# A change to a kernel

A Trainium2 kernel in raw Bass. Each change is traced through the code before it is run; then its result is given, and at the end why.

## The inputs

From the reference program:

~~~python
D_MODEL = 1024
BATCH = 1
SEQ = 512
DEPTH = 2
N_MIXERS = 2
N_POOL_LAYERS = (DEPTH + N_MIXERS - 1) // N_MIXERS
N_MLA_LAYERS = DEPTH // N_MIXERS
EXPAND = 2
POOL_WIDTH = EXPAND * D_MODEL
POOL_WINDOWS = (2, 4, 8, 16)
N_POOL_GROUPS = len(POOL_WINDOWS)
POOL_GROUP = POOL_WIDTH // N_POOL_GROUPS
N_HEADS = 16
QK_NOPE_DIM = 128
QK_ROPE_DIM = 64
QK_HEAD_DIM = QK_NOPE_DIM + QK_ROPE_DIM
V_HEAD_DIM = 128
Q_LORA_RANK = 384
KV_LORA_RANK = 256
MLA_WIDTH = N_HEADS * V_HEAD_DIM
MLA_IN_WIDTH = Q_LORA_RANK + KV_LORA_RANK + QK_ROPE_DIM + MLA_WIDTH
ROPE_THETA = 10000.0
Q_BLOCK = 128
EPS = 1e-6
DEPTH_2 = 1
CHUNK = 64
SGU_CHUNK = 128
HEAD_DIM = 64
D_ATTN = D_MODEL // 2
N_ATTN_HEADS = D_ATTN // HEAD_DIM
D_SGU = D_MODEL // 2
SGU_GROUP_DIM = 64
N_SGU_GROUPS = D_SGU // SGU_GROUP_DIM
D_MIX = D_ATTN + D_SGU
D_IN = 3 * D_ATTN + N_ATTN_HEADS + 2 * D_SGU
D_FF = -(-8 * D_MODEL // (3 * 256)) * 256
_drawn_inputs = setup_inputs
def setup_inputs(seed=0):
    out = dict(first_inputs(seed))
    for name, value in second_inputs(seed + 1).items():
        if name != "x":
            out[name + "_2"] = value
    return out
def setup_inputs(seed=0):
    import zlib
    import numpy as np
    out = dict(_drawn_inputs(seed))
    spreads = {}
    factors = {'pool_norm': 3.101,
     'pool_scale': 4.881,
     'mla_norm': 8.0,
     'mla_q_norm': 8.0,
     'mla_kv_norm': 8.0,
     'sgu_ln_g_2': 5.489,
     'sgu_ln_b_2': 32.084}
    for name, (base, spread) in spreads.items():
        noise = np.random.default_rng([zlib.crc32(name.encode()), seed]).standard_normal(out[name].shape)
        drawn = base * np.exp(spread * noise) if base else spread * noise
        out[name] = __import__('jax').numpy.asarray(drawn.astype(out[name].dtype))
    for name, factor in factors.items():
        out[name] = (out[name] * factor).astype(out[name].dtype)
    return out
~~~

## The kernel

This version passes the check below. Parts that the changes do not touch are left out, as marked.

~~~python
from contextlib import ExitStack
import numpy as np
import concourse.bass as bass
from concourse import mybir
P = 128
S = 512
NB = S // P
D = 1024
DC = D // P
POOL_W = 2048
WINDOWS = (2, 4, 8, 16)
PAD = max(WINDOWS)
PC = POOL_W // P
PG = PC // len(WINDOWS)
POOL_ORDER = [PG * (len(WINDOWS) - 1 - n % len(WINDOWS)) + n // len(WINDOWS) for n in range(PC)]
HEADS, NOPE, ROPE, VD = 16, 128, 64, 128
HALF = ROPE // 2
QC, KC = 384 // P, 256 // P
LC = QC + KC
MLA_SCALE = float(NOPE + ROPE) ** -0.5
GH = P // HALF
GROUPS = HEADS // GH
FOX_HEADS, FOX_D = 8, 64
FOX_PAIRS = FOX_HEADS // 2
D_ATTN = FOX_HEADS * FOX_D
SGU_G, SGU_D = 8, 64
D_SGU = SGU_G * SGU_D
AC = D_ATTN // P
SC = D_SGU // P
SGU_HALF = 64
# ... lines 31 to 36 stand in the diff
COLUMN = [sum(S - P * c for c in range(b)) for b in range(NB + 1)]
SCORE_BANK = (0, 0, 1, 2)
SCORE_AT = (0, P, 0, 0)
# ... lines 40 to 42 left out
COLUMN_SIZES = (("pool_norm", DC), ("pool_scale", PC), ("mla_norm", DC), ("q_norm", QC), ("kv_norm", KC),
                ("final_norm", DC), ("mix_norm", DC), ("out_norm", DC), ("ffn_norm", DC),
# ... lines 45 to 52 stand in the diff
MIX = (("q", 0), ("k", 0), ("z", 0), ("z", 1), ("v", 0), ("v", 1), ("v", 2), ("v", 3), ("q", 1), ("k", 1),
       ("q", 2), ("k", 2), ("z", 2), ("z", 3), ("q", 3), ("k", 3), ("z", 4), ("z", 5), ("z", 6), ("z", 7))
MIXED = {unit: TILE["mix"] + i for i, unit in enumerate(MIX)}
QUARTER = D_SGU // 2
GATED = QUARTER + FOX_HEADS
WIDE = 4 * GATED
WIDE_TILES = (MIXED["z", 0], MIXED["z", 1])
# ... lines 60 to 64 left out
RING = 4
RAW = 2
HALF_D = D // 2
AHEAD = RING - 1
GROUP_TILES = ((("k", 0), ("rope", 0), ("rope", 1)), (("k", 1), ("q", 0), ("q", 1)), (("k", 2), ("q", 2)),
               (("k", 3), ("q", 3)), tuple(("v", b) for b in range(NB)))
UNITS = [(kind, g, j) for g in range(GROUPS) for tile in GROUP_TILES for kind, j in tile]
# ... lines 72 to 83 stand in the diff
    turn_1, turns = max(1, -(-first // RING)), (n - tail) // RING
    done = min(turn_1 * RING, n)
    for unit in range(first, done):
        yield 0, unit
    if turns > turn_1 + 1:
        with engine.Fori(turn_1, turns) as turn:
            for j in range(RING):
                yield turn, j
        done = turns * RING
    for unit in range(done, n):
        yield 0, unit
def starts(turn, j, n):
    return isinstance(turn, int) and j < n
class NormSemaphores:
    def __init__(self, sem, stage, before, chunks, common):
        self.before, self.chunks = before, chunks
        self.mean, self.prepared, self.inv, self.xg_hi, self.xg_lo = common
        self.x_ready = sem(f"{stage}_x_ready") if stage != "pool" else None
        self.squared = sem(f"{stage}_squared")
        self.summed = sem(f"{stage}_summed")
class HeadSemaphores:
    def __init__(self, sem, kind):
        self.scores = sem(f"{kind}_scores")
        self.peaks = sem(f"{kind}_peaks")
        self.exped = sem(f"{kind}_exped")
        self.transposed = sem(f"{kind}_transposed")
        self.prob_t_hi = sem(f"{kind}_prob_t_hi")
# ... lines 111 to 117 stand in the diff
    X = mybir.AxisListType.X
    ctx = ExitStack()
    with ctx:
        def sem(name):
            return ctx.enter_context(nc.semaphore(name))
        def sb(name, shape, dtype=f32):
            return ctx.enter_context(nc.sbuf_tensor(name, shape, dtype))
        def place(kib, name, shape, dtype=f32):
            with ExitStack() as s:
                if kib:
                    s.enter_context(nc.sbuf_tensor(f"below_{name}", [P, int(kib * 256)], f32))
                return s.enter_context(nc.sbuf_tensor(name, shape, dtype))
        def plain(ap):
            return ap.bitcast(f32)
# ... lines 132 to 141 left out
        ones = sb("ones", [P, P])
        inv = sb("inv", [P, S])
# ... lines 144 to 146 left out
        inv_sum = sb("inv_sum", [P, 2, NB])
# ... lines 148 to 165 left out
        y_hi = place(48, "y_hi", [P, PC, S], f32r)
        y_lo = place(16, "y_lo", [P, PC, S], f32r)
# ... lines 168 to 170 left out
        cos, sin = place(153, "cos", [P, S]), place(155, "sin", [P, S])
        lat = place(126, "lat", [P, LC, S])
        mla_xg_hi, mla_xg_lo = (place(80 + 16 * i, f"mla_xg_{i}", [P, DC, S], f32r) for i in range(2))
# ... lines 174 to 176 left out
        lat_sq, lat_sqsum = place(112, "lat_sq", [P, LC, S]), place(122, "lat_sqsum", [P, 2, S])
        v_hi, v_lo = (place(76 + 8 * i, f"v_{i}", [P, NB, S], f32r) for i in range(2))
# ... lines 179 to 188 stand in the diff
        fv_hi, fv_lo = (place(48 + 8 * i, f"fv_{i}", [P, NB, D_ATTN], f32r) for i in range(2))
        c_parts = place(64, "c_parts", [FOX_HEADS, 4, S], f32r)
# ... lines 191 to 215 left out
        bank = [ctx.enter_context(nc.psum_tensor(f"bank{b}", [P, S], f32)) for b in range(8)]
        MEAN_BANK = 7
        def col(name, k=0):
            at = COLUMNS[name] + k
            return cols[:, at:at + 1]
        tile_loaded = [sem(f"tile_loaded_{i}") for i in range(RAW)]
        tile_hi, tile_lo, tile_used = sem("tile_hi"), sem("tile_lo"), sem("tile_used")
# ... lines 223 to 226 left out
        norm = {n: NormSemaphores(sem, n, before, DC * i, common)
# ... lines 228 to 235 left out
        y_hi_done, y_lo_done = sem("y_hi_done"), sem("y_lo_done")
        chunk_done = sem("chunk_done")
        pos_in, angle_ready, table_done = sem("pos_in"), sem("angle_ready"), sem("table_done")
        mla_evac, lat_squared, lat_summed = sem("mla_evac"), sem("lat_squared"), sem("lat_summed")
        lat_mean, lat_prepared, lat_inv = sem("lat_mean"), sem("lat_prepared"), sem("lat_inv")
        lat_ready, lat_hi_done, lat_lo_done = sem("lat_ready"), sem("lat_hi_done"), sem("lat_lo_done")
        rope_k_summed = sem("rope_k_summed")
# ... lines 243 to 250 stand in the diff
        inv_t_sum, inv_t_ready = sem("inv_t_sum"), sem("inv_t_ready")
        v_summed, fv_hi_done, fv_lo_done = sem("v_summed"), sem("fv_hi_done"), sem("fv_lo_done")
# ... lines 253 to 274 left out
        def wait_unit(engine, u):
            if ends_tile(u):
# ... lines 277 to 282 stand in the diff
            b, half = divmod(i, 2)
# ... lines 284 to 288 left out
        def _(sp):
            sp.dma_start(raw[:, 0, 0:D], stream[0]).then_inc(tile_loaded[0], 16)
            for i in range(4):
                sp.dma_start(x[:, 2 * i:2 * i + 2, :], x_in[:, 2 * i:2 * i + 2, :]).then_inc(x_loaded[i], 16)
            sp.dma_start(raw[:, 1, 0:D], stream[1]).then_inc(tile_loaded[1], 16)
            def load(turn, j):
                if not starts(turn, j, RAW):
                    sp.wait_ge(tile_lo, turn * RING + (j - RAW + 1))
                    if isinstance(turn, int) and j in WIDE_TILES:
                        sp.dma_start(raw[:, j % RAW, :], stream_wide[j - WIDE_TILES[0]]).then_inc(tile_loaded[j % RAW], 16)
                    else:
                        sp.dma_start(raw[:, j % RAW, 0:D], stream[turn * RING + j]).then_inc(tile_loaded[j % RAW], 16)
            def rope_rows(g, part, halves):
                if part == 0:
                    sp.wait_ge(turned_hi_done, 2 * g + 2)
                else:
                    sp.wait_ge(turned_lo_done, 2 * g + 2)
                for i in halves:
                    source, at = (turned_hi, turned_lo)[part], HALF * (2 * part + i)
# ... lines 308 to 321 stand in the diff
                if h == 0:
                    sp.wait_ge(c_ready, 1)
                    sp.wait_ge(stacked_ones, 1)
                if h >= 2:
                    sp.wait_ge(fox.scores, 3 * (h - 1))
                for at, which, source in ((0, 0, fq_hi), (FOX_D, 0, fq_lo), (0, 1, fq_hi), (0, 2, fk_hi), (FOX_D, 2, fk_hi),
                                          (0, 3, fk_lo)):
# ... lines 329 to 335 stand in the diff
                load(0, TILE["mix"] + i)
                for h in heads_after.get(i, ()):
                    stack_head(h)
            sp.wait_ge(fox.scores, 3 * FOX_HEADS)
            sp.dma_start(x[:], spill).then_inc(x_back, 16)
# ... lines 341 to 344 left out
            sp.wait_ge(stored, 16 * 2 * NB)
        @block.gpsimd
        def _(pool):
# ... lines 348 to 357 left out
            def low_tiles(n, first=0):
                for turn, j in sweep(pool, n, first=first):
                    pool.wait_ge(tile_hi, turn * RING + (j + 1))
# ... lines 361 to 371 stand in the diff
            for step, blocks in enumerate(((0, 1), (2, 3), (0, 1, 2, 3))):
                for b in blocks:
                    if step < 2:
# ... lines 375 to 379 left out
                        pool.tensor_tensor(zv[:, b, :], zv[:, b, :], ln_b[:], ALU.add).then_inc(zvn_ready, 1)
# ... lines 381 to 384 left out
                    low_tiles(TILE["mix"] + i + 1, first=TILE["mix"] + i)
            low_tiles(N_TILES, first=TILE["mix"] + 24)
        @block.scalar
        def _(act):
            own = [0]
            def settle(instruction):
                own[0] += 1
                instruction.then_inc(asteps, 1)
                act.wait_ge(asteps, own[0])
            def split_tile(stage, turn, j):
                t = TILE[stage] + j + AHEAD
                if isinstance(turn, int) and t >= N_TILES:
                    return
                act.wait_ge(tile_loaded[t % RAW], turn * (16 * RING // RAW) + 16 * (t // RAW + 1))
                if not starts(turn, t, RING):
                    act.wait_ge(tile_used, turn * RING + (t - RING + 1))
                width = WIDE if isinstance(turn, int) and t in WIDE_TILES else D
                act.activation(w_hi[:, t % RING, 0:width], raw[:, t % RAW, 0:width], ACT.Copy).then_inc(tile_hi, 1)
# ... lines 403 to 414 left out
            split_tile("pool_u", 0, -3)
# ... lines 416 to 420 left out
            split_tile("pool_u", 0, -2)
# ... lines 422 to 426 left out
                    split_tile("pool_u", 0, -1)
            for n in range(PC):
                split_tile("pool_u", 0, n)
# ... lines 430 to 435 left out
                split_tile("pool_z", 0, n)
# ... lines 437 to 459 left out
                split_tile("pool_group", 0, n)
# ... lines 461 to 465 left out
            out_stage("pool_out", lambda k: norm_in_chunk(norm["mla"], k, mla_xg_hi, mla_sq, mla_sqsum, lambda c: col("mla_norm", c)))
            def unit_high(u):
# ... lines 468 to 473 stand in the diff
            def prepare_tile(g, i):
# ... lines 475 to 481 stand in the diff
            def prepare(g, j):
                for i in (j,) if j < GH - 1 else (j, GH):
                    prepare_tile(g, i)
            def turn_split(g):
                act.wait_ge(turned, 2 * g + 2)
                if g:
                    act.wait_ge(rope_q_in, 256 * g)
# ... lines 489 to 500 stand in the diff
                if u == LC + 1:
# ... lines 502 to 505 left out
                    act.activation(rope_k_hi[:], bank[5][:], ACT.Copy).then_inc(rope_k_hi_done, 1)
                if u == LC + 3:
                    for i in range(LC):
                        act.wait_ge(lat_ready, i + 1)
                        act.activation(lat_hi[:, i, :], lat[:, i, :], ACT.Copy).then_inc(lat_hi_done, 1)
                if u > LC + 1:
                    n = u - LC - 2
                    act.wait_ge(mla_evac, LC + 1 + n + 1)
# ... lines 514 to 521 stand in the diff
                    if b == 0 and h:
                        act.wait_ge(s.transposed, NB * h)
# ... lines 524 to 527 left out
            def normalise_last(h, target, before=0):
                b = NB - 1
                act.wait_ge(sum_inverted, before + h + 1)
                act.activation(target[:, ROW[b]:ROW[b + 1]], target[:, ROW[b]:ROW[b + 1]], ACT.Copy,
                               scale=inv_sum[:, h % 2, b:b + 1]).then_inc(probs, 1)
            def transposed_high(s, h, target, blocks=range(NB)):
                if h:
                    act.wait_ge(s.weighted, h)
                for b in blocks:
                    act.wait_ge(s.transposed, NB * h + b + 1)
                    act.activation(target[:, COLUMN[b]:COLUMN[b + 1]], bank[3 + b % 2][:, 0:S - P * b],
                                   ACT.Copy).then_inc(s.prob_t_hi, 1)
# ... lines 540 to 544 left out
            for h in range(HEADS):
                g, j = h // GH + 1, h % GH
                transposed_high(mla, h, prob_t_hi)
                if h + 1 < HEADS:
# ... lines 549 to 560 stand in the diff
            for k in range(14, PC):
                y_high(k, PC)
            n = norm["mix"]
            def mix_norm_chunk(k):
                act.wait_ge(n.x_ready, k + 1)
                act.activation(mix_xg_hi[:, k, :], x[:, k, :], ACT.Copy, scale=gain12[:, k:k + 1]).then_inc(n.xg_hi, 1)
# ... lines 567 to 577 left out
                split_tile("mix", 0, i - AHEAD)
# ... lines 579 to 687 left out
            def act_high(turn, n):
                index = turn * 2 + n
# ... lines 690 to 724 left out
        def _(dve):
            own = [0]
            def settle(instruction):
                own[0] += 1
                instruction.then_inc(steps, 1)
                dve.wait_ge(steps, own[0])
# ... lines 731 to 734 left out
            def sum_chunk(n, k, pairs):
                if k:
# ... lines 737 to 739 left out
                    for total, square in pairs:
                        dve.tensor_tensor(total, total, square(k), ALU.add).then_inc(n.summed, 1)
# ... lines 742 to 744 left out
            def norm_mean(n, b, source_scale=1.0 / D):
                dve.wait_ge(n.mean, n.before + 1)
                settle(dve.tensor_scalar(mean_sq[:], b[:], source_scale, EPS, ALU.mult, ALU.add))
# ... lines 748 to 754 stand in the diff
                    if k < DC:
                        take_bank(stage, n, k)
                    if k:
                        norm_chunk(n, k - 1, xg_hi, xg_lo, gain, [(sqsum[:], lambda c: sq[:, c % 2, :])])
# ... lines 759 to 798 left out
                dve.wait_ge(tile_used, TILE["pool_u"] + c + 1)
# ... lines 800 to 814 left out
                dve.wait_ge(tile_used, TILE["pool_z"] + c + 1)
# ... lines 816 to 824 left out
                    dve.wait_ge(tile_used, TILE["pool_group"] + c // 2 + 1)
# ... lines 826 to 836 left out
            def unit_low(u):
                kind, g, j = u
                hi, lo = {"k": (k_hi, k_lo), "q": (q_hi, q_lo), "v": (v_hi, v_lo)}[kind]
                dve.wait_ge(unit_hi, hi_units(u))
                dve.tensor_tensor(lo[:, j, :], bank[UNIT_BANK[UNIT[u]]][:], plain(hi[:, j, :]), ALU.subtract).then_inc(unit_evac, 1)
            def turn_half(g, j):
                u = ("rope", g, j)
                source = bank[UNIT_BANK[UNIT[u]]][:]
                wait_unit(dve, u)
                if j == 0:
                    if g:
                        dve.wait_ge(turned_lo_done, 2 * g)
                        dve.wait_ge(turned_hi_done, 2 * g)
                    settle(dve.tensor_tensor(turned_1[:], source, cos[:], ALU.mult))
                    dve.tensor_tensor(turned_2[:], source, sin[:], ALU.mult).then_inc(unit_evac, 1)
                else:
                    settle(dve.tensor_tensor(rope_t[:], source, sin[:], ALU.mult))
# ... lines 854 to 860 stand in the diff
                    dve.wait_ge(turned_hi_done, 2 * g + i + 1)
                    dve.tensor_tensor(turned_lo[:, i, :], t[:], plain(turned_hi[:, i, :]), ALU.subtract).then_inc(turned_lo_done, 1)
            def prepare_tile(g, i):
                for kind, k in GROUP_TILES[i]:
                    if kind == "rope":
# ... lines 866 to 872 stand in the diff
                source = bank[u % 4][:]
                if u < LC:
                    dve.tensor_tensor(lat[:, u, :], source, inv[:], ALU.mult).then_inc(mla_evac, 1)
                elif u == LC:
                    dve.wait_ge(table_done, 2)
                    dve.tensor_tensor(rope_a[0:ROPE, :], bank[u % 4][0:ROPE, :], cos[0:ROPE, :], ALU.mult)
                    dve.scalar_tensor_tensor(rope_a[ROPE:P, :], bank[u % 4][ROPE:P, :], col("rope_sign")[ROPE:P, :],
                                             sin[ROPE:P, :], ALU.mult, ALU.mult).then_inc(mla_evac, 1)
                    dve.wait_ge(mla_evac, LC + 1)
                    dve.tensor_tensor(rope_a[:], rope_a[:], inv[:], ALU.mult).then_inc(rope_k_ready, 1)
# ... lines 883 to 911 left out
            def peaks(s, h, scale, banks):
                for i in banks:
                    blocks = ((0, 1), (2,), (3,))[i]
                    dve.wait_ge(s.scores, 3 * h + i + 1)
                    if h >= 2:
                        dve.wait_ge(s.exped, NB * (h - 1))
                    for b in blocks:
                        target = bank[i][:, SCORE_AT[b]:SCORE_AT[b] + P * (b + 1)]
                        t = dve.tensor_tensor_reduce(out=target, in0=target, in1=mask[:, S - P * (b + 1):], scale=-scale, scalar=LARGEST,
                                                     op0=ALU.add, op1=ALU.min, accum_out=neg_peak[:, h % 2, b:b + 1])
                    t.then_inc(s.peaks, 1)
            def normalise(s, h, prob, before=0):
                dve.wait_ge(s.exped, NB * (h + 1))
                dve.reciprocal(inv_sum[:, h % 2, :], row_sum[:, h % 2, :]).then_inc(sum_inverted, 1)
                dve.wait_ge(sum_inverted, before + h + 1)
# ... lines 927 to 929 left out
            def transposed_low(s, h, hi, lo, blocks):
                for b in blocks:
                    dve.wait_ge(s.prob_t_hi, NB * h + b + 1)
# ... lines 933 to 938 stand in the diff
                prepare_tile(0, j)
            peaks(mla, 0, MLA_SCALE, (0, 1, 2))
            normalise(mla, 0, prob)
            prepare_tile(0, GH)
            for h in range(HEADS):
# ... lines 944 to 961 stand in the diff
            for k in range(DC + 1):
                if k < DC:
                    take_bank("mla_out", n, k)
                if k:
                    norm_chunk(n, k - 1, mix_xg_hi, mix_xg_lo, lambda c: gain12[:, c:c + 1], pairs)
            dve.wait_ge(n.mean, n.before + 1)
            settle(dve.tensor_scalar(mean_sq[:], bank[6][:], 1.0 / D, EPS, ALU.mult, ALU.add))
            dve.reciprocal(mean_sq[:], mean_sq[:]).then_inc(n.prepared, 1)
            dve.wait_ge(n.inv, n.before + 1)
            dve.wait_ge(n.mean, n.before + 2)
# ... lines 972 to 1031 left out
            def gate_groups(groups):
                dve.wait_ge(z_gelu, 2)
                for g in groups:
                    dve.wait_ge(sgu_mixed, g // 2 * 2 + 2)
                    mine = zu[:, :, SGU_D * g:SGU_D * (g + 1)]
                    at = NB * SGU_D * (g % 2)
# ... lines 1038 to 1130 left out
            def act_low(turn, n):
                index = turn * 2 + n
# ... lines 1133 to 1167 left out
        def _(pe):
            def three(target, a_hi, a_lo, b_hi, b_lo, start, stop):
                pe.matmul(target, a_hi, b_hi, start=start, stop=False)
                pe.matmul(target, a_hi, b_lo, start=False, stop=False)
                return pe.matmul(target, a_lo, b_hi, start=False, stop=stop)
            def wblock(t, i, width=P):
                return w_hi[:, t % RING, width * i:width * (i + 1)], w_lo[:, t % RING, width * i:width * (i + 1)]
            def wait_tile(turn, t):
                pe.wait_ge(tile_lo, turn * RING + (t + 1))
            def projection(stage, turn, j, b, xg_hi, xg_lo, first=None):
                t = TILE[stage] + j
                wait_tile(turn, t)
                for k in range(DC):
                    if first is not None:
                        pe.wait_ge(first.xg_lo, first.chunks + k + 1)
                    last = three(b[:], *wblock(t, k), xg_hi[:, k, :], xg_lo[:, k, :], k == 0, k == DC - 1)
                last.then_inc(tile_used, 1)
# ... lines 1185 to 1200 stand in the diff
                    pe.wait_ge(in_evac, turn * RING + (j - 3))
                projection("pool_u", turn, j, bank[j % 4], pool_xg_hi, pool_xg_lo, n if starts(turn, j, 1) else None)
# ... lines 1203 to 1205 left out
            for turn, j in sweep(pe, PC):
                pe.wait_ge(in_evac, turn * RING + (PC + j - 3))
                projection("pool_z", turn, j, bank[j % 4], pool_xg_hi, pool_xg_lo)
            for i in range(PC * PG // 8):
# ... lines 1210 to 1213 left out
                for half in range(2):
# ... lines 1215 to 1219 left out
                    for k in range(PG):
                        last = three(bank[c % 4][:], *wblock(t, PG * half + k), pooled_hi[:, PG * group + k, :],
                                     pooled_lo[:, PG * group + k, :], k == 0, k == PG - 1)
                    last.then_inc(tile_used if half else half_tile, 1)
            out_product("pool_out", 0)
            def unit(u):
# ... lines 1226 to 1235 stand in the diff
                if kind == "v":
                    for c in range(KC):
                        hi, lo = wblock(t, c, S)
                        a = slice(P * j, P * (j + 1))
                        last = three(b[:], lat_hi[:, QC + c, a], lat_lo[:, QC + c, a], hi, lo, c == 0, c == KC - 1)
                else:
                    first, chunks, base = QC if kind == "k" else 0, CHUNKS_OF[kind], unit_place(kind, j)[1]
                    for c in range(chunks):
                        last = three(b[:], *wblock(t, base + c), lat_hi[:, first + c, :], lat_lo[:, first + c, :],
                                     c == 0, c == chunks - 1)
                last.then_inc(tile_used if ends_tile(u) else unit_done, 1)
            def prepare_tile(g, i):
                for kind, k in GROUP_TILES[i]:
# ... lines 1249 to 1255 stand in the diff
                    pe.wait_ge(mla_evac, u - 3)
                if u == EARLY:
                    pe.wait_ge(lat_lo_done, LC)
# ... lines 1259 to 1263 left out
                if u == LC + 1:
                    pe.wait_ge(rope_k_ready, 1)
                    pe.matmul(bank[5][:], fold[:], rope_a[:], start=True, stop=True).then_inc(rope_k_summed, 1)
                    for i in range(2):
# ... lines 1268 to 1274 stand in the diff
                    i, at, n = SCORE_BANK[b], SCORE_AT[b], P * (b + 1)
                    if h and b != 1:
                        pe.wait_ge(mla.exped, NB * (h - 1) + (2, 3, 4)[i])
                    target = bank[i][:, at:at + n]
                    a = slice(P * b, P * (b + 1))
                    three(target, q_hi[:, j, a], q_lo[:, j, a], k_hi[:, j, 0:n], k_lo[:, j, 0:n], True, False)
                    pe.matmul(target, rope_q[:, g % 2, j, a], rope_k_hi[:, 0:n], start=False, stop=False)
                    last = pe.matmul(target, rope_q[:, g % 2, j, a], rope_k_lo[:, 0:n], start=False, stop=True)
                    if b:
                        last.then_inc(mla.scores, 1)
# ... lines 1285 to 1293 left out
            def weigh_mla(h):
# ... lines 1295 to 1301 stand in the diff
                    r = slice(COLUMN[b], COLUMN[b + 1])
                    last = three(bank[5][:, P * b:S], v_hi[:, b, a], v_lo[:, b, a], prob_t_hi[:, r], prob_t_lo[:, r],
                                 b == 0, b == NB - 1)
                last.then_inc(mla.weighted, 1)
# ... lines 1306 to 1325 stand in the diff
            def sgu_tile(i, blocks=range(NB)):
                t = MIXED["z", i]
                wait_tile(0, t)
                for b in blocks:
# ... lines 1330 to 1334 left out
                    at = QUARTER * (b % 2)
# ... lines 1336 to 1380 left out
            def sgu_mix(groups):
                for g in groups:
# ... lines 1383 to 1388 left out
                    at = NB * SGU_D * (g % 2)
                    three(bank[SGU_BANK[g // 2]][:, at:at + NB * SGU_D].rearrange("p (b d) -> p b d", b=NB), ws_hi[:, w],
                          ws_lo[:, w], zvn_hi[:, :, c], zvn_lo[:, :, c], True, True).then_inc(sgu_mixed, 1)
            def scores_fox(h, banks):
                slot, tail = stacked[:, h % 2], FOX_D + 4
                pe.wait_ge(head_stacked[h % 2], 8 * 16 * (h // 2 + 1))
                for i in banks:
                    blocks = ((0, 1), (2,), (3,))[i]
# ... lines 1397 to 1540 left out
def kernel(x, positions, pool_norm, pool_w_in, pool_w_group, pool_scale, pool_w_out, mla_norm, mla_w_in,
# ... lines 1542 to 1554 left out
    stream = np.zeros((N_TILES, P, 8 * P), np.float32)
# ... lines 1556 to 1559 left out
    def outputs(tile, w, at=0):
        for k in range(w.shape[0] // P):
            put(tile, at + P * k, rows(w, k))
# ... lines 1563 to 1568 left out
    for name, w in (("pool_out", pool_w_out), ("mla_out", mla_w_out)):
        chunks = w.shape[0] // P
# ... lines 1571 to 1575 left out
    for n in range(LC):
        outputs(t + n, mla_w_in[:, P * n:P * (n + 1)])
    half_1 = mla_w_in[:, LC * P:LC * P + HALF]
    half_2 = mla_w_in[:, LC * P + HALF:LC * P + ROPE]
# ... lines 1580 to 1586 stand in the diff
        group = slice(GH * g, GH * (g + 1))
        for tile in GROUP_TILES[:GH]:
            for kind, j in tile:
# ... lines 1590 to 1599 left out
        for i, kind in enumerate(("q", "k")):
# ... lines 1601 to 1603 left out
    stream_wide = np.zeros((len(WIDE_TILES), P, WIDE), np.float32)
    for c in range(4):
        at = gates + FOX_HEADS + (D_SGU if c < 2 else 0) + QUARTER * (c % 2)
        for k in range(DC):
            part = rows(w_in, k)[:, at:at + QUARTER]
# ... lines 1609 to 1626 left out
    columns = np.concatenate([as_columns(v) for v in (
        pool_norm, pool_scale, mla_norm, mla_q_norm, mla_kv_norm, final_norm, mix_norm, out_norm, ffn_norm,
        b_s, np.tile(inv_freq, GH), sign)], axis=1)
    counts = np.tile((1.0 / np.arange(1, PAD + 1)).astype(np.float32), (P, 1))
    lines = np.tile(np.concatenate([b_f, ln_g, ln_b, final_norm_2]), (P, 1))
    arrays = {
# ... lines 1633 to 1639 left out
        "stream_wide": stream_wide,
    }
    arrays = {k: np.ascontiguousarray(v) for k, v in arrays.items()}
# ... lines 1643 to 1649 stand in the diff
~~~

## The check

Each version is built for the chip and then run in the instruction-level simulator with its race detector on. The run must end, and the outputs must be finite and agree with the reference within bounds. A version can fail by a data race, a semaphore race, a deadlock, NaN or inf, wrong values, a read of memory that it has not written, or a refusal by the build. The simulator fills memory that was never written with NaN and refuses most reads of bytes that still belong to an earlier tile. The race detector takes semaphore waits and drains, with what follows from them, as order. Queue order serves between TensorE's matmuls and transposes, except in the row-tile case below; on another engine it does not order a compute instruction's write after an earlier compute instruction's read, whatever the distance. It also counts as data races, when nothing orders them, two engines on one PSUM bank and 32-partition quadrant, reads included; two matmuls from different row tiles of one tiling mode into one bank and quadrant; and two Pool instructions in which different Q7 cores both read or both write the same 16 partitions, the cores being counted from each operand's start partition. A wait on an engine's compute instruction covers its earlier compute instructions. Most reads of SBUF or PSUM bytes last written under another tensor's name are refused, padding included.

## Change 1, to the kernel above

~~~diff
--- before.py
+++ after.py
@@ -31,6 +31,7 @@
 FF = 2816
 FC = FF // P
 EPS = 1e-6
+ZN = PC - 3
 MASKED = -1e30
 LARGEST = 3e38
 ROW = [P * b * (b + 1) // 2 for b in range(NB + 1)]
@@ -45,8 +46,8 @@
                 ("b_s", SGU_G), ("inv_freq", 1), ("rope_sign", 1))
 COLUMNS = {name: sum(n for _, n in COLUMN_SIZES[:i]) for i, (name, _) in enumerate(COLUMN_SIZES)}
 N_COLUMNS = sum(n for _, n in COLUMN_SIZES)
-TILE_SIZES = (("pool_u", PC), ("pool_z", PC), ("pool_group", PC * PG // 8), ("pool_out", PC), ("mla_in", LC + 1 + PC + 1),
-              ("heads", 5 * GROUPS - 1), ("mla_out", PC), ("mix", 20),
+TILE_SIZES = (("pool_u", PC), ("pool_z", PC), ("pool_group", PC * PG // 8), ("pool_out", PC), ("mla_in", LC + 1 + ZN + 1),
+              ("heads", 5 * GROUPS - 1), ("mla_late", PC - ZN), ("mla_out", PC), ("mix", 20),
               ("mix_out", DC), ("ffn_up", 2 * FC), ("ffn_down", FC))
 TILE = {name: sum(n for _, n in TILE_SIZES[:i]) for i, (name, _) in enumerate(TILE_SIZES)}
 N_TILES = sum(n for _, n in TILE_SIZES)
@@ -72,12 +73,15 @@
 UNIT = {u: i for i, u in enumerate(UNITS)}
 UNIT_BANK = [(4 + i) % 8 for i in range(10)] + [6, 7, 5, 6] + [6 + i % 2 for i in range(14, len(UNITS))]
 CHUNKS_OF = {"k": KC, "q": QC, "rope": QC}
+ZX_PARTS = ((108, 3), (143, 3), (72, 1), (64, 1))
+OUT_BANK = {"pool_out": 4, "mla_out": 7}
+ZX_AT = [(i, c) for i, (_, n) in enumerate(ZX_PARTS) for c in range(n)]
 def unit_place(kind, j):
     for i, tile in enumerate(GROUP_TILES):
         if (kind, j) in tile:
             before = tile[:tile.index((kind, j))]
             return i, 0 if kind == "v" else sum(CHUNKS_OF[k] for k, _ in before)
-EARLY = LC + 1 + PC - 3
+EARLY = LC + 1 + ZN - 3
 def group_tile(g, i):
     return TILE["mla_in"] + EARLY if (g, i) == (0, 0) else TILE["heads"] - 1 + len(GROUP_TILES) * g + i
 def sweep(engine, n, tail=0, first=0):
@@ -111,7 +115,7 @@
         self.prob_t_lo = sem(f"{kind}_prob_t_lo")
         self.weighted = sem(f"{kind}_weighted")
         self.out = sem(f"{kind}_out")
-def build(nc, x_in, stream, columns, counts_in, positions, rows_in, w_s, stream_wide, spill, out):
+def build(nc, x_in, stream, columns, counts_in, positions, rows_in, w_s, stream_wide, spill, xg_spill, out):
     f32, f32r, i32 = mybir.dt.float32, mybir.dt.float32r, mybir.dt.int32
     ACT = mybir.ActivationFunctionType
     ALU = mybir.AluOpType
@@ -179,10 +183,11 @@
         k_hi, k_lo = (place(8 * i, f"k_{i}", [P, GH, S], f32r) for i in range(2))
         q_hi, q_lo = (place(92 + 8 * i, f"q_{i}", [P, GH, S], f32r) for i in range(2))
         rope_q = place(112, "rope_q", [P, 2, GH, S], f32r)
+        zx = [place(at, f"zx_{i}", [P, n, 2, S], f32r) for i, (at, n) in enumerate(ZX_PARTS)]
         prob = place(128, "prob", [P, ROW[NB]])
         prob_t_hi, prob_t_lo = (place(133 + 5 * i, f"prob_t_{i}", [P, COLUMN[NB]], f32r) for i in range(2))
         turned_1, turned_2 = place(72, "turned_1", [P, S]), place(74, "turned_2", [P, S])
-        rope_t = place(143, "rope_t", [P, S])
+        rope_t, rope_2 = place(143, "rope_t", [P, S]), place(108, "rope_2", [P, S])
         turned_hi, turned_lo = (place(145 + 4 * i, f"turned_hl_{i}", [P, 2, S], f32r) for i in range(2))
         fq_hi, fq_lo = (place(16 + 8 * i, f"fq_{i}", [P, FOX_PAIRS, S], f32r) for i in range(2))
         fk_hi, fk_lo = (place(32 + 8 * i, f"fk_{i}", [P, FOX_PAIRS, S], f32r) for i in range(2))
@@ -243,8 +248,10 @@
         rope_k_ready, rope_k_hi_done, rope_k_lo_done = sem("rope_k_ready"), sem("rope_k_hi_done"), sem("rope_k_lo_done")
         mz_silu = sem("mz_silu")
         x_spilled, x_back = sem("x_spilled"), sem("x_back")
+        zx_spilled, zx_back = sem("zx_spilled"), sem("zx_back")
         unit_done, unit_hi, unit_evac = sem("unit_done"), sem("unit_hi"), sem("unit_evac")
         turned, turned_hi_done, turned_lo_done, rope_q_in = sem("turned"), sem("turned_hi_done"), sem("turned_lo_done"), sem("rope_q_in")
+        rope_copied, turn_steps, y_last_done = sem("rope_copied"), sem("turn_steps"), sem("y_last_done")
         mla, fox = HeadSemaphores(sem, "mla_head"), HeadSemaphores(sem, "fox_head")
         probs, sum_inverted = sem("head_probs"), sem("sum_inverted")
         qk_ready, qk_hi, qk_lo = sem("qk_ready"), sem("qk_hi"), sem("qk_lo")
@@ -277,6 +284,10 @@
                 engine.wait_ge(tile_used, unit_tile(u) + 1)
             else:
                 engine.wait_ge(unit_done, sum(not ends_tile(o) for o in UNITS[:UNIT[u] + 1]))
+        def by_scalar(u):
+            return u[0] == "rope" and u[1] > 0 and u[2] == 1
+        def evacuated(u):
+            return sum(not by_scalar(o) for o in UNITS[:UNIT[u] + 1])
         def hi_units(u):
             return sum(o[0] != "rope" for o in UNITS[:UNIT[u] + 1])
         def store(engine, i):
@@ -308,14 +319,25 @@
                     for h in range(GH):
                         sp.dma_start(plain(rope_q[at:at + HALF, g % 2, h, :]),
                                      plain(source[HALF * h:HALF * h + HALF, i, :])).then_inc(rope_q_in, 16)
+            def reload(i):
+                first, n = ZX_AT.index((i, 0)), ZX_PARTS[i][1]
+                sp.dma_start(plain(zx[i][:]), xg_spill[:, first:first + n, :, :]).then_inc(zx_back, 16)
             for turn, j in sweep(sp, TILE["heads"]):
                 load(turn, j)
-            for i in range(5 * GROUPS):
+            for i in range(5 * GROUPS + 1):
                 load(0, TILE["heads"] + i)
                 if i < 4:
                     rope_rows(0, i // 2, (i % 2,))
-                elif i >= 8 and (i - 3) % 5 < 2:
-                    rope_rows((i - 3) // 5, (i - 3) % 5, (0, 1))
+                elif i >= 9 and (i - 4) % 5 < 2:
+                    rope_rows((i - 4) // 5, (i - 4) % 5, (0, 1))
+            sp.wait_ge(mla.scores, 3 * 12)
+            sp.wait_ge(zx_spilled, 32)
+            sp.wait_ge(rope_q_in, 256 * GROUPS)
+            for i in range(3):
+                reload(i)
+            load(0, TILE["heads"] + 5 * GROUPS + 1)
+            sp.wait_ge(tile_used, group_tile(GROUPS - 1, GH) + 1)
+            reload(3)
             def stack_head(h):
                 pair, rows, slot = h // 2, slice(FOX_D * (h % 2), FOX_D * (h % 2 + 1)), plain(stacked[:, h % 2])
                 sp.wait_ge(qk_lo, 2 * pair + 2)
@@ -329,7 +351,7 @@
                     sp.dma_start(slot[at:at + FOX_D, which, :], plain(source[rows, pair, :])).then_inc(head_stacked[h % 2], 16)
                 for at, which, part in ((FOX_D, 1, 0), (FOX_D + 2, 3, 2)):
                     sp.dma_start(slot[at:at + 2, which, :], plain(c_parts[h:h + 1, part:part + 2, :])).then_inc(head_stacked[h % 2], 16)
-            for turn, j in sweep(sp, TILE["mix"], first=TILE["heads"] + 5 * GROUPS):
+            for turn, j in sweep(sp, TILE["mix"], first=TILE["heads"] + 5 * GROUPS + 2):
                 load(turn, j)
             heads_after = {11: (0, 1), 13: (2, 3), 17: (4, 5), 19: (6,), 21: (7,)}
             for i in range(26):
@@ -361,11 +383,31 @@
                     width = WIDE if isinstance(turn, int) and j in WIDE_TILES else D
                     pool.tensor_tensor(w_lo[:, j % RING, 0:width], raw[:, j % RAW, 0:width], plain(w_hi[:, j % RING, 0:width]),
                                        ALU.subtract).then_inc(tile_lo, 1)
-            low_tiles(TILE["mla_out"] + RING)
-            for k in range(PC):
-                pool.wait_ge(y_hi_done, PC + k + 1)
-                pool.tensor_tensor(y_lo[:, k, :], z[:, k, :], plain(y_hi[:, k, :]), ALU.subtract).then_inc(y_lo_done, 1)
-            first = TILE["mla_out"] + RING
+            def turn_rows(g):
+                pool.wait_ge(unit_evac, evacuated(("rope", g, 0)))
+                pool.wait_ge(rope_copied, g)
+                for i, (t, table, op) in enumerate(((turned_1, sin, ALU.subtract), (turned_2, cos, ALU.add))):
+                    pool.tensor_tensor(rope_t[:], rope_2[:], table[:], ALU.mult).then_inc(turn_steps, 1)
+                    pool.wait_ge(turn_steps, 2 * g - 1 + i)
+                    pool.tensor_tensor(t[:], t[:], rope_t[:], op).then_inc(turned, 1)
+                    pool.wait_ge(turned, 2 * g + i + 1)
+                for i, t in enumerate((turned_1, turned_2)):
+                    pool.wait_ge(turned_hi_done, 2 * g + i + 1)
+                    pool.tensor_tensor(turned_lo[:, i, :], t[:], plain(turned_hi[:, i, :]), ALU.subtract).then_inc(turned_lo_done, 1)
+            first = 0
+            for g in range(1, GROUPS):
+                low_tiles(group_tile(g, 0) + AHEAD + 1, first=first)
+                first = group_tile(g, 0) + AHEAD + 1
+                turn_rows(g)
+            low_tiles(TILE["mla_out"] + 1, first=first)
+            first = TILE["mla_out"] + 1
+            for n, chunks in enumerate((range(0, 4), range(4, 6), range(6, 8), ())):
+                if n:
+                    low_tiles(first + 1, first=first)
+                    first += 1
+                for k in chunks:
+                    pool.wait_ge(y_hi_done, PC + k + 1)
+                    pool.tensor_tensor(y_lo[:, k, :], z[:, k, :], plain(y_hi[:, k, :]), ALU.subtract).then_inc(y_lo_done, 1)
             low_tiles(TILE["mix"], first=first)
             for i in range(20):
                 low_tiles(TILE["mix"] + i + 1, first=TILE["mix"] + i)
@@ -468,6 +510,7 @@
                 kind, g, j = u
                 if u == ("k", 0, 0):
                     act.wait_ge(x_spilled, 16)
+                    act.wait_ge(zx_spilled, 32)
                 target = {"k": k_hi, "q": q_hi, "v": v_hi}[kind]
                 wait_unit(act, u)
                 act.activation(target[:, j, :], bank[UNIT_BANK[UNIT[u]]][:], ACT.Copy).then_inc(unit_hi, 1)
@@ -475,7 +518,14 @@
                 for n, (kind, k) in enumerate(GROUP_TILES[i]):
                     if kind != "rope":
                         unit_high((kind, g, k))
-                    if n == 0:
+                    elif by_scalar((kind, g, k)):
+                        wait_unit(act, (kind, g, k))
+                        if g > 1:
+                            act.wait_ge(turned, 2 * g)
+                        act.activation(rope_2[:], bank[UNIT_BANK[UNIT[(kind, g, k)]]][:], ACT.Copy).then_inc(rope_copied, 1)
+                    if g and i == 1 and n == 0:
+                        turn_split(g)
+                    if n == (1 if g and i == 1 else 0):
                         t = group_tile(g, i)
                         stage = "mla_in" if t < TILE["heads"] else "heads"
                         split_tile(stage, 0, t - TILE[stage])
@@ -489,12 +539,16 @@
                 for i, t in enumerate((turned_1, turned_2)):
                     act.activation(turned_hi[:, i, :], t[:], ACT.Copy).then_inc(turned_hi_done, 1)
             act.dma_start(spill, x[:]).then_inc(x_spilled, 16)
-            for u in range(LC + 1 + PC):
+            for u in range(LC + 1 + ZN):
                 if u == EARLY:
                     prepare_tile(0, 0)
                 split_tile("mla_in", 0, u + int(u >= EARLY))
                 if u == 0:
                     norm_root(norm["mla"])
+                if u == 1:
+                    act.wait_ge(norm["mla"].xg_lo, norm["mla"].chunks + DC)
+                    for i, part in enumerate((mla_xg_hi, mla_xg_lo)):
+                        act.dma_start(xg_spill[:, :, i, :], plain(part[:])).then_inc(zx_spilled, 16)
                 if 1 <= u <= LC:
                     act.wait_ge(mla_evac, u)
                     act.activation(lat_sq[:, u - 1, :], lat[:, u - 1, :], ACT.Square).then_inc(lat_squared, 1)
@@ -514,8 +568,8 @@
                     act.activation(z[:, n, :], z[:, n, :], ACT.Silu).then_inc(mz_silu, 1)
                 if u == EARLY:
                     turn_split(0)
-            act.wait_ge(mla_evac, LC + 1 + PC)
-            act.activation(z[:, PC - 1, :], z[:, PC - 1, :], ACT.Silu).then_inc(mz_silu, 1)
+            act.wait_ge(mla_evac, LC + 1 + ZN)
+            act.activation(z[:, ZN - 1, :], z[:, ZN - 1, :], ACT.Silu).then_inc(mz_silu, 1)
             def exps(s, h, target):
                 for b in range(NB):
                     act.wait_ge(s.peaks, 3 * h + SCORE_BANK[b] + 1)
@@ -549,12 +603,18 @@
                     exps(mla, h + 1, prob)
                     normalise_last(h + 1, prob)
                 if g < GROUPS:
-                    if j == 1:
-                        turn_split(g)
                     prepare(g, j)
-                elif h == 12:
+                elif h < HEADS - 1:
+                    split_tile("mla_late", 0, h - 12)
+                else:
                     split_tile("mla_out", 0, 0)
-                for k in {12: range(0, 4), 13: range(4, 8), 14: (8, 9), 15: range(10, 14)}.get(h, ()):
+                if h > 12:
+                    n = h - 13 + ZN
+                    act.wait_ge(mla_evac, LC + 1 + n + 1)
+                    act.activation(z[:, n, :], z[:, n, :], ACT.Silu).then_inc(mz_silu, 1)
+                    if h + 2 < HEADS:
+                        settle(act.activation(inv_sum[:, h % 2, 0:1], ones[:, 0:1], ACT.Exp))
+                for k in {12: range(0, 4), 13: range(4, 6), 14: range(6, 8), 15: range(8, 14)}.get(h, ()):
                     y_high(k, PC)
             act.wait_ge(mla.weighted, HEADS)
             act.dma_start(x[:], spill).then_inc(x_back, 16)
@@ -748,7 +808,7 @@
                 dve.reciprocal(mean_sq[:], mean_sq[:]).then_inc(n.prepared, 1)
             def take_bank(stage, n, k):
                 dve.wait_ge(tile_used, TILE[stage] + 2 * (k + 1))
-                dve.tensor_tensor(x[:, k, :], bank[(k + 4) % 8][:], x[:, k, :], ALU.add).then_inc(n.x_ready, 1)
+                dve.tensor_tensor(x[:, k, :], bank[(k + OUT_BANK[stage]) % 8][:], x[:, k, :], ALU.add).then_inc(n.x_ready, 1)
             def residual(stage, name, xg_hi, xg_lo, sq, sqsum, gain):
                 n = norm[name]
                 for k in range(DC + 1):
@@ -854,7 +914,7 @@
                     dve.tensor_tensor(turned_1[:], turned_1[:], rope_t[:], ALU.subtract).then_inc(turned, 1)
                     dve.wait_ge(turned, 2 * g + 1)
                     dve.tensor_tensor(rope_t[:], source, cos[:], ALU.mult).then_inc(unit_evac, 1)
-                    dve.wait_ge(unit_evac, UNIT[u] + 1)
+                    dve.wait_ge(unit_evac, evacuated(u))
                     dve.tensor_tensor(turned_2[:], turned_2[:], rope_t[:], ALU.add).then_inc(turned, 1)
             def turned_low(g):
                 for i, t in enumerate((turned_1, turned_2)):
@@ -866,7 +926,7 @@
                         turn_half(g, k)
                     else:
                         unit_low((kind, g, k))
-            for u in range(LC + 1 + PC):
+            for u in range(LC + 1 + ZN):
                 if u == EARLY:
                     prepare_tile(0, 0)
                 dve.wait_ge(tile_used, TILE["mla_in"] + u + 1 + int(u >= EARLY))
@@ -933,6 +993,10 @@
                     dve.tensor_tensor(lo[:, COLUMN[b]:COLUMN[b + 1]], bank[3 + b % 2][:, 0:S - P * b],
                                       plain(hi[:, COLUMN[b]:COLUMN[b + 1]]), ALU.subtract).then_inc(s.prob_t_lo, 1)
             def prepare(g, j):
+                if j == 0:
+                    unit_low(("k", g, 0))
+                    turn_half(g, 0)
+                    return
                 for i in (j,) if j < GH - 1 else (j, GH):
                     prepare_tile(g, i)
             for j in range(1, GH):
@@ -944,18 +1008,23 @@
                 g, j = h // GH + 1, h % GH
                 transposed_low(mla, h, prob_t_hi, prob_t_lo, (0, 1))
                 if h + 1 < HEADS:
-                    peaks(mla, h + 1, MLA_SCALE, (0,))
+                    peaks(mla, h + 1, MLA_SCALE, (0, 1))
                 transposed_low(mla, h, prob_t_hi, prob_t_lo, (2, 3))
                 if h + 1 < HEADS:
-                    peaks(mla, h + 1, MLA_SCALE, (1, 2))
+                    peaks(mla, h + 1, MLA_SCALE, (2,))
                     normalise(mla, h + 1, prob)
                 dve.wait_ge(mla.weighted, h + 1)
                 dve.wait_ge(mz_silu, h + 1)
                 dve.tensor_tensor(z[:, h, :], bank[5][:], z[:, h, :], ALU.mult).then_inc(mla.out, 1)
                 if g < GROUPS:
-                    if j == 1:
-                        turned_low(g)
                     prepare(g, j)
+                elif h < HEADS - 1:
+                    n = h - 12
+                    dve.wait_ge(tile_used, TILE["mla_late"] + n + 1)
+                    dve.tensor_tensor(z[:, ZN + n, :], bank[6 + n % 2][:], inv[:], ALU.mult).then_inc(mla_evac, 1)
+            for k in range(8, PC):
+                dve.wait_ge(y_hi_done, PC + k + 1)
+                dve.tensor_tensor(y_lo[:, k, :], z[:, k, :], plain(y_hi[:, k, :]), ALU.subtract).then_inc(y_last_done, 1)
             n = norm["mix"]
             dve.wait_ge(x_back, 16)
             pairs = [(mix_sqsum[:, i, :], lambda c, i=i: mix_sq[:, c % 2, i, :]) for i in range(2)]
@@ -1185,16 +1254,21 @@
             def mean(sem_in, value, total, b, sem_out):
                 pe.wait_ge(sem_in, value)
                 pe.matmul(b[:], ones[:], total, start=True, stop=True).then_inc(sem_out, 1)
-            def out_product(stage, before):
-                for turn, j in sweep(pe, PC, tail=PC):
-                    t = TILE[stage] + j
-                    wait_tile(turn, t)
-                    for i in range(8):
-                        k = 8 * (j % 2) + i
-                        if j < 2:
-                            pe.wait_ge(y_lo_done, before + k + 1)
-                        last = three(bank[(j // 2 + 4) % 8][:], *wblock(t, i), y_hi[:, k, :], y_lo[:, k, :], k == 0, k == PC - 1)
+            def out_tile(stage, j, before, part):
+                t = TILE[stage] + j
+                wait_tile(0, t)
+                for i in part:
+                    k = 8 * (j % 2) + i
+                    if j < 2 and before and k >= 8:
+                        pe.wait_ge(y_last_done, k - 7)
+                    elif j < 2:
+                        pe.wait_ge(y_lo_done, before + k + 1)
+                    last = three(bank[(j // 2 + OUT_BANK[stage]) % 8][:], *wblock(t, i), y_hi[:, k, :], y_lo[:, k, :], k == 0, k == PC - 1)
+                if part[-1] == 7:
                     last.then_inc(tile_used, 1)
+            def out_product(stage, before, first=0):
+                for j in range(first, PC):
+                    out_tile(stage, j, before, range(8))
             n = norm["pool"]
             for turn, j in sweep(pe, PC):
                 if not starts(turn, j, 4):
@@ -1226,10 +1300,12 @@
                 kind, g, j = u
                 i = UNIT[u]
                 before = [n for n in range(i) if UNIT_BANK[n] == UNIT_BANK[i]]
-                if before:
-                    pe.wait_ge(unit_evac, before[-1] + 1)
+                if before and by_scalar(UNITS[before[-1]]):
+                    pe.wait_ge(rope_copied, UNITS[before[-1]][1])
+                elif before:
+                    pe.wait_ge(unit_evac, evacuated(UNITS[before[-1]]))
                 elif i == 4:
-                    pe.wait_ge(mla_evac, LC + 1 + PC)
+                    pe.wait_ge(mla_evac, LC + 1 + ZN)
                 t = unit_tile(u)
                 wait_tile(0, t)
                 b = bank[UNIT_BANK[i]]
@@ -1249,7 +1325,7 @@
                     unit((kind, g, k))
             pe.wait_ge(made, 3)
             n = norm["mla"]
-            for u in range(LC + 1 + PC):
+            for u in range(LC + 1 + ZN):
                 if u < 4:
                     pe.wait_ge(n.x_ready, u + 5)
                 else:
@@ -1268,7 +1344,7 @@
                         mean(lat_summed, i + 1, lat_sqsum[:, i, :], bank[6 + i], lat_mean)
             def scores_mla(h, blocks):
                 g, j = divmod(h, GH)
-                pe.wait_ge(unit_evac, UNIT[("q", g, j if h else GH - 1)] + 1)
+                pe.wait_ge(unit_evac, evacuated(("q", g, j if h else GH - 1)))
                 if j == 0:
                     pe.wait_ge(rope_q_in, 256 * (g + 1))
                 for b in blocks:
@@ -1295,7 +1371,7 @@
                 if h:
                     pe.wait_ge(mla.out, h)
                 j = h % GH
-                pe.wait_ge(unit_evac, UNIT[("v", h // GH, NB - 1)] + 1)
+                pe.wait_ge(unit_evac, evacuated(("v", h // GH, NB - 1)))
                 for b in range(NB):
                     pe.wait_ge(mla.prob_t_lo, NB * h + b + 1)
                     a = slice(VD * j, VD * (j + 1))
@@ -1306,20 +1382,37 @@
             def prepare(g, j):
                 for i in (j,) if j < GH - 1 else (j, GH):
                     prepare_tile(g, i)
+            def late_gate(n):
+                t = TILE["mla_late"] + n
+                wait_tile(0, t)
+                pe.wait_ge(zx_back, 16 * len(ZX_PARTS))
+                if n < 2:
+                    pe.wait_ge(unit_evac, evacuated(UNITS[-2 + n]))
+                else:
+                    pe.wait_ge(mla_evac, LC + 1 + ZN + 1)
+                for k in range(DC):
+                    i, c = ZX_AT[k]
+                    last = three(bank[6 + n % 2][:], *wblock(t, k), zx[i][:, c, 0, :], zx[i][:, c, 1, :], k == 0, k == DC - 1)
+                last.then_inc(tile_used, 1)
             for j in range(1, GH):
                 prepare_tile(0, j)
             scores_mla(0, range(NB))
             prepare_tile(0, GH)
             for h in range(HEADS):
                 g, j = h // GH + 1, h % GH
-                for blocks in ((0, 1), (2, 3)):
+                for blocks, behind in (((0, 1), (0, 1, 2)), ((2, 3), (3,))):
                     transposes(mla, h, prob, probs, NB * (h + 1), blocks)
                     if h + 1 < HEADS:
-                        scores_mla(h + 1, blocks)
+                        scores_mla(h + 1, behind)
+                    else:
+                        pe.wait_ge(mla_evac, LC + 1 + ZN + 2)
+                        out_tile("mla_out", 0, PC, range(4) if blocks[0] == 0 else range(4, 8))
                 weigh_mla(h)
                 if g < GROUPS:
                     prepare(g, j)
-            out_product("mla_out", PC)
+                elif h < HEADS - 1:
+                    late_gate(h - 12)
+            out_product("mla_out", PC, 1)
             n = norm["mix"]
             def qk_tile(m):
                 projection("mix", 0, MIXED["qk"[m % 2], m // 2] - TILE["mix"], bank[QK_BANK[m]], mix_xg_hi, mix_xg_lo, n if m == 0 else None)
@@ -1580,7 +1673,7 @@
     outputs(t + LC, np.concatenate([half_1, half_2, half_2, half_1], axis=1))
     for n in range(PC):
         at = LC * P + ROPE + P * n
-        outputs(t + LC + 1 + n + int(LC + 1 + n >= EARLY), mla_w_in[:, at:at + P])
+        outputs(t + LC + 1 + n + int(LC + 1 + n >= EARLY) if n < ZN else TILE["mla_late"] + n - ZN, mla_w_in[:, at:at + P])
     w_q = mla_w_q_b.reshape(QC * P, HEADS, NOPE + ROPE)
     w_kv = mla_w_kv_b.reshape(KC * P, HEADS, NOPE + VD)
     for g in range(GROUPS):
@@ -1643,7 +1736,8 @@
     nc = bacc.Bacc("TRN2", target_bir_lowering=False, num_devices=1)
     args = [nc.dram_tensor(k, v.shape, mybir.dt.from_np(v.dtype), kind="ExternalInput").ap() for k, v in arrays.items()]
     spill = nc.dram_tensor("spill", (P, DC, S), mybir.dt.float32, kind="Internal").ap()
+    xg_spill = nc.dram_tensor("xg_spill", (P, DC, 2, S), mybir.dt.float32, kind="Internal").ap()
     out = nc.dram_tensor("out", (P, NB, D), mybir.dt.float32, kind="ExternalOutput").ap()
-    build(nc, *args, spill, out)
+    build(nc, *args, spill, xg_spill, out)
     r = run_bass_kernel_spmd(nc, [arrays], core_ids=[0])
     return r.results[0]["out"].transpose(1, 0, 2).reshape(1, S, D)
~~~

### Trace

1. The hunks in order.
 - ZN = 13; tile table: "mla_in" shrinks by 3 to 5+1+13+1 = 20, new "mla_late" of 3 follows "heads" (5·4−1 = 19).
 - ZX_PARTS places at KiB 108, 143, 72, 64 with 3, 3, 1, 1 chunks; OUT_BANK gives mla_out base 7; EARLY = 16.
 - DRAM xg_spill; buffers zx, rope_2 (108); semaphores zx_spilled, zx_back, rope_copied, turn_steps, y_last_done.
 - by_scalar and evacuated redefine unit_evac counts.
 - SP: loads move, reloads are added. Pool: turn_rows, y_lo for chunks 0–7. Act: spill DMAs, rope_2 copies, late silu. DVE: late gates, y_lo 8–15. PE: late_gate, out_tile, score order. Host: tile order.

2. Tile order. PE consumes mla_in 20 tiles, heads 19, late 3, then mla_out. The host puts n<13 at t+LC+1+n+int(≥16) and others at mla_late+n−13. Index 6+n≥16 means n≥10, leaving slot 16 for group tile (0,0) = mla_in+EARLY. Slots 0..15, 17..19 are filled. This closes.

3. Act split_tile leads by AHEAD = 3. In prepare_tile(g,i) it splits t+3. The last group tile is (3,4) = heads−1+19 = heads+18, split to heads+21 = mla_late+2. Then h=12,13,14 split mla_late n=0,1,2 (+3), giving mla_out+0,1,2, and h=15 splits mla_out 0 (+3). Count is continuous; the splits need tile_used t−3, i.e. split of mla_out+0 requires tile_used ≥ mla_out−3, the first tile before late: (3,4). Available at h=12.

4. SP loads. The loop covers range(21): heads+0..20; then after the reload waits heads+21; sweep continues at heads+22. Load of t waits tile_lo ≥ t−1. Is heads+21 loaded in time? It is mla_late+2, loaded after mla.scores ≥ 36, meaning heads 0..11 scored. Act splits heads+21 in prepare(3,3) at h=11, in tile (3,4). PE reaches scores(11) at h=10 in its loop, giving 3·12. So scores 36 are reached without that tile. rope_q_in 256·4 needs rope rows of g=3, issued at i with (i−4)//5 = 3: i = 19 and 20. Those wait on turned_hi/lo 8. Do these halt loads needed earlier? At i=20 load heads+20 precedes rope_rows(3,1). turned_lo(3) on Pool comes after low_tiles(group_tile(3,0)+4): group_tile(3,0) = heads−1+15 = heads+14, so tiles through heads+17, needing SP load heads+17: issued. turn_split on Act for g=3 is inside tile (3,1), after unit_high k1; Act by then has split up to heads+14+3 = heads+17. Consistent, and Pool does not need heads+18 before turn_rows.

5. Same for g=1: group_tile(1,0) = heads+4; Pool low tiles through heads+7, then turn_rows(1). SP must have loaded heads+7 before blocking at i=9; yes. For rope rows at i=9,10, loads heads+9, heads+10 wait tile_lo heads+8, heads+9, which Pool does after turn_rows; Pool is not waiting on SP there. Act split of heads+8 sits in tile (1,1) at n==1, after turn_split. Order on Act in (1,1): k1 high, turn_split, then q0, split. turn_split waits turned 4, made by Pool needing unit_evac of ("rope",1,0) and rope_copied ≥ 1. Both belong to tile (1,0).

6. DVE in tile (1,0): prepare j==0 does unit_low k and turn_half(g,0). turn_half waits turned_lo/hi ≥ 2g, writes turned_1, turned_2 then increments unit_evac. Is turned_1's settled multiply covered by Pool's unit_evac wait? turned_2 is later on DVE, so it covers it. evacuated(("rope",1,0)) counts excluding ("rope",1,1) later; fine. evacuated(u) for the g=0 j=1 unit: nothing earlier excluded. Good.

7. Pool turn arithmetic. turn_steps wait is 2g−1+i: g=1, i=0: 1; i=1: 2; g=2: 3,4. Right. Second trip writes rope_t after the first t read it: waits turned 2g+1. For the next g, rope_t write follows turned 2g+2. Formula: x1·cos − x2·sin, x2·cos + x1·sin: turned_1 = src1·cos, turned_2 = src1·sin; rope_2·sin subtracted, rope_2·cos added. Agrees with the DVE form. Act's rope_2 overwrite for g>1 waits turned 2g, i.e. group g−1 finished. For g=1, rope_2 at 108 was q_lo? q_lo spans 100–108, rope_q 112–128; so 108–110 is free except zx_0 108–126?

8. zx sizes: one chunk is 2·512·4 = 4 KiB. zx_0 at 108, 3 chunks: 108–120, which overlaps rope_q (112–128) first half: rope_q [P,2,4,512] is 16 KiB, slot 0 112–120, slot 1 120–128. Group 3 uses slot 1 (g%2=1), so slot 0 is free after group 2's heads 8..11 are scored. mla.scores ≥ 36 covers it. zx_1 at 143, 12 KiB: 143–155, over rope_t 143–145, turned_hi 145–149, turned_lo 149–153, and 153–155 cos. cos's last reader is Pool turn_rows(3); turned and rope_t too. The rope_q_in 1024 wait follows turned_lo_done 8, Pool's last op, and the DMAs that read turned_hi/lo. zx_2 at 72: 72–76 over turned_1/turned_2: last read by Pool and Act, covered. sin at 155 is untouched. zx_3 at 64–68.

9. What lies at 64–68? y_lo at 16 with 32 KiB spans 16–48, y_hi 48–80, mla_xg 80–112. So y_hi 48–80 covers 64–76, overlapping zx_2 and zx_3. 1 chunk of y_hi is 2 KiB, so zx_3 covers chunks 8, 9 and zx_2 covers 12, 13. Act writes y_hi 8–13 only at h=15, after `act.wait_ge(mla_evac, LC + 1 + n + 1)` with n=15, that is 22: DVE has drained the third late gate, so PE has finished reading zx. v_hi begins at 76, past zx_2. Whatever lat splits lie at 64–68 are read last by group 3's v units (the exact places are left out); reload(3) waits `tile_used` for tile (3,4). Closed.

10. Who writes xg_spill? Act waits `xg_lo` at chunks+8 before both DMAs; zx_spilled reaches 32 before SP reloads and before Act's first k high. q_hi (92) and v (76) over mla_xg therefore follow the DMA reads. Both completions are required in full, so sharing one semaphore is sound; likewise zx_back at 64.

11. Late gates. UNITS has 56 entries; 54 and 55 sit in banks 6 and 7. late_gate(0) waits unit 54's evacuation, (1) unit 55's, (2) mla_evac 20, which is late gate 0 leaving bank 6. mla_out j=0 goes to bank 7 after mla_evac 21. DVE multiplies by inv into z[13..15], and Act's silus give mz_silu 14, 15, 16 at h=13, 14, 15, in time for the DVE wait h+1. Could late_gate(0) hang on zx_back? Reload(3) needs the tile before it, already consumed at h=11. No cycle.

12. Bank reuse in units: unit 16 (rope1, g=1) is in bank 6; unit 18 waits rope_copied 1, Act's copy. Unit 17 in bank 7 waits evacuated(rope0). A wrong count would be one too many, yet by_scalar units are excluded on both sides.

13. Does the dummy Exp into `inv_sum[:, h % 2, 0:1]` race? It runs only at h=13 (slot 1). Act has just passed sum_inverted for head 14, which follows DVE's reads for head 13 in DVE order. The next writer, the reciprocal for head 15, waits exped 64, behind the settle. No race.

14. Output at h=15: PE waits y_lo 0–3, then 4–7. Pool interleaves: tile mla_out+0, chunks 0–3, tile +1, chunks 4–5, tile +2, chunks 6–7, tile +3. Act splits +0, +1, +2 at h=12, 13, 14 and writes y_hi 0–7 by h=14. Chunks 8–15 are DVE's, with y_last_done k−7 from 1 to 8. No cycle: DVE's part begins after its head loop, and PE's j=1 after weigh_mla(15).

15. Output banks become 7, 0, 1, 2, 3, 4, 5, 6, and take_bank uses the same OUT_BANK. Banks 0–2 were exped and 3, 4 read by transposed_low before weigh(15); bank 5 is taken at k=6, after y_last_done 8, hence after mla.out 16. Bank 6 was emptied at mla_evac 22.
 The next users are the mix projections: by the printed waits alone, qk_tile(0) starts after xg_lo of chunk 0, when DVE need have taken output banks for k=0 and 1 only, now 7 and 0 rather than 4 and 5. QK_BANK and any x_ready wait before the call are in lines left out, so this cannot be settled here.

16. DVE's mix mean in bank 6 follows all sums, so it also follows take_bank(7) from bank 6. The score regrouping (0,1,2),(3) matches the peaks order (0,1),(2): DVE's wait 3h+2 is met before the second transposes.

17. Weighing. The riskiest new accesses are the zx reloads over rope_q slot 0, the turned buffers, cos and y_hi; `sp.wait_ge(mla.scores, 3 * 12)`, `sp.wait_ge(rope_q_in, 256 * GROUPS)` and Act's mla_evac 22 close them. The shifted output banks against the first mix projection remain the only open risk, a PSUM race if unseen lines do not cover it. No printed line shows a fault, so a pass is the forecast.

Verdict before the run: it passes the check (chance of passing: 69 in 100).

### Result

The version passed the check. It also gave the right result on a Trainium2 chip.

## Why change 1 passed

A near version read memory that it had not written, or went out of bounds:

~~~text
RuntimeError: Attempt to read data for sbuf tensor zx_3 (id: 115) accessed memory that's potentially conflicting with
  - y_hi (line 133, 
~~~

From that version to this one:

~~~diff
--- before.py
+++ after.py
@@ -402,5 +402,5 @@
             low_tiles(TILE["mla_out"] + 1, first=first)
             first = TILE["mla_out"] + 1
-            for n, chunks in enumerate((range(0, 4), range(4, 6), range(6, 10), ())):
+            for n, chunks in enumerate((range(0, 4), range(4, 6), range(6, 8), ())):
                 if n:
                     low_tiles(first + 1, first=first)
@@ -615,5 +615,5 @@
                     if h + 2 < HEADS:
                         settle(act.activation(inv_sum[:, h % 2, 0:1], ones[:, 0:1], ACT.Exp))
-                for k in {12: range(0, 4), 13: range(4, 6), 14: range(6, 10), 15: range(10, 14)}.get(h, ()):
+                for k in {12: range(0, 4), 13: range(4, 6), 14: range(6, 8), 15: range(8, 14)}.get(h, ()):
                     y_high(k, PC)
             act.wait_ge(mla.weighted, HEADS)
@@ -1023,5 +1023,5 @@
                     dve.wait_ge(tile_used, TILE["mla_late"] + n + 1)
                     dve.tensor_tensor(z[:, ZN + n, :], bank[6 + n % 2][:], inv[:], ALU.mult).then_inc(mla_evac, 1)
-            for k in range(10, PC):
+            for k in range(8, PC):
                 dve.wait_ge(y_hi_done, PC + k + 1)
                 dve.tensor_tensor(y_lo[:, k, :], z[:, k, :], plain(y_hi[:, k, :]), ALU.subtract).then_inc(y_last_done, 1)
@@ -1260,6 +1260,6 @@
                 for i in part:
                     k = 8 * (j % 2) + i
-                    if j < 2 and before and k >= 10:
-                        pe.wait_ge(y_last_done, k - 9)
+                    if j < 2 and before and k >= 8:
+                        pe.wait_ge(y_last_done, k - 7)
                     elif j < 2:
                         pe.wait_ge(y_lo_done, before + k + 1)
~~~

The weakest place is 64 to 68 KiB. `y_hi = place(48, "y_hi", [P, PC, S], f32r)` has 2 KiB per chunk, so chunks 8 and 9 cover exactly `zx_3`, which `ZX_PARTS` places at 64. `late_gate(2)` still reads `zx_3` after `weigh_mla(14)`.

In the passing version `15: range(8, 14)` puts those writes at h = 15. There Act has first met `act.wait_ge(mla_evac, LC + 1 + n + 1)` with n = 15, which is 22. DVE makes the 22nd increment after taking the third late gate from bank 6, so PE has finished every zx read. Chunks 12 and 13, over `zx_2` at 72 to 76, pass the same wait.

The near version wrote chunks 8 and 9 at h = 14 (`14: range(6, 10)`). Act's wait there is 21, which covers only the second late gate. The third gate could then find `y_hi` bytes under `zx_3`. The message names `zx_3` and `y_hi`; that the chunks were 8 and 9 is likely, since only they overlap it. The other three edits of the near diff move the low parts and their waits with the writes.

The rule, from the check's text, is that most reads of SBUF or PSUM bytes last written under another tensor's name are refused. On a chip the gate would likely take wrong data; not run.

The trace in hindsight. The forecast was right, and by the right cause. Step 9 decided it: `y_hi` chunks 8 and 9 lie on `zx_3`, and Act's wait for `mla_evac` 22 comes before their writes.

Step 5 is false in "wait tile_lo heads+8, heads+9, which Pool does after turn_rows". `low_tiles(group_tile(g, 0) + AHEAD + 1, first=first)` with g = 1 brings `tile_lo` to heads+8 before `turn_rows(1)`; only heads+9 comes after it. The absence of a cycle stands.

Step 7 calls 108 to 110 KiB free but for `zx_0`, and puts the end of `zx_0` at 126, which step 8 corrects to 120. `mla_xg_lo`, at 96 to 112, lies there too. No harm follows, because Act's first `rope_2` write comes after its waits for `zx_spilled` 32 and `mla_evac` 19, when the spill and the early projections have read `mla_xg_lo`.

Step 9 rested on left-out lines for the places of the lat splits, and step 15 for `QK_BANK` and the waits before the first mix projection. The pass settles step 15's open bank doubt for the simulator, and the right result on the chip shows no harm there.

To carry over. When a buffer is placed over chunks of another that is written later, compute which chunks overlap and check that the wait before each such write counts the last read of the buffer, not the one before it.
